# A change to a kernel

A Trainium2 kernel in raw Bass. Each change is traced through the code before it is run; then its result is given, and at the end why.

## The inputs

From the reference program:

~~~python
D_MODEL = 1024
BATCH = 1
SEQ = 512
DEPTH = 2
HEAD_DIM = 64
DIFF_HEADS = 4
DIFF_QK_W = DIFF_HEADS * 2 * HEAD_DIM
DIFF_V_W = DIFF_HEADS * 2 * HEAD_DIM
DIL_HEADS = 8
DIL_W = DIL_HEADS * HEAD_DIM
DIL_PATTERNS = ((128, 1), (512, 4), (2048, 16))
HGRN_HEADS = 4
HGRN_DK = 128
HGRN_DV = 128
HGRN_K_W = HGRN_HEADS * HGRN_DK
HGRN_V_W = HGRN_HEADS * HGRN_DV
HGRN_CHUNK = 64
N_BRANCH = 3
D_FF = 2816
Q_BLOCK = 128
NORM_EPS = 1e-6
N_ALIBI = DIFF_HEADS + DIL_HEADS
ALIBI_A_IDX = (0, 3, 6, 9)
ALIBI_B_IDX = (1, 2, 4, 5, 7, 8, 10, 11)
IN_SIZES = (DIFF_QK_W, DIFF_QK_W, DIFF_V_W, DIL_W, DIL_W, DIL_W,
            HGRN_K_W, HGRN_K_W, HGRN_K_W, HGRN_V_W, HGRN_V_W, N_BRANCH * D_MODEL)
D_IN = sum(IN_SIZES)
kernel_name = "hybrid_diffattn_dilated_hgrn2_gated_encoder"
_drawn_inputs = setup_inputs
def setup_inputs(seed: int = 0) -> dict:
    key = jax.random.key(seed)
    ks = jax.random.split(key, 24)
    f32 = jnp.float32
    dense = lambda k, shape, fan_in: jax.random.normal(k, shape, f32) * fan_in ** -0.5
    gain = lambda k, shape: 1.0 + 0.02 * jax.random.normal(k, shape, f32)
    return {
        "x": jax.random.normal(ks[0], (BATCH, SEQ, D_MODEL), f32),
        "ffn1_norm": gain(ks[1], (DEPTH, D_MODEL)),
        "ffn1_w_gate": dense(ks[2], (DEPTH, D_MODEL, D_FF), D_MODEL),
        "ffn1_w_up": dense(ks[3], (DEPTH, D_MODEL, D_FF), D_MODEL),
        "ffn1_w_down": dense(ks[4], (DEPTH, D_FF, D_MODEL), D_FF),
        "mix_norm": gain(ks[5], (DEPTH, D_MODEL)),
        "w_in": dense(ks[6], (DEPTH, D_MODEL, D_IN), D_MODEL),
        "diff_lambda_q1": 0.1 * jax.random.normal(ks[7], (DEPTH, HEAD_DIM), f32),
        "diff_lambda_k1": 0.1 * jax.random.normal(ks[8], (DEPTH, HEAD_DIM), f32),
        "diff_lambda_q2": 0.1 * jax.random.normal(ks[9], (DEPTH, HEAD_DIM), f32),
        "diff_lambda_k2": 0.1 * jax.random.normal(ks[10], (DEPTH, HEAD_DIM), f32),
        "diff_subln": gain(ks[11], (DEPTH, 2 * HEAD_DIM)),
        "hgrn_lower_bounds": 0.1 * jax.random.normal(ks[12], (DEPTH, HGRN_K_W), f32),
        "hgrn_norm": gain(ks[13], (DEPTH, HGRN_DV)),
        "w_branch_a": dense(ks[14], (DEPTH, DIFF_V_W, D_MODEL), DIFF_V_W),
        "w_branch_b": dense(ks[15], (DEPTH, DIL_W, D_MODEL), DIL_W),
        "w_branch_c": dense(ks[16], (DEPTH, HGRN_V_W, D_MODEL), HGRN_V_W),
        "w_out": dense(ks[17], (DEPTH, D_MODEL, D_MODEL), D_MODEL),
        "ffn2_norm": gain(ks[18], (DEPTH, D_MODEL)),
        "ffn2_w_gate": dense(ks[19], (DEPTH, D_MODEL, D_FF), D_MODEL),
        "ffn2_w_up": dense(ks[20], (DEPTH, D_MODEL, D_FF), D_MODEL),
        "ffn2_w_down": dense(ks[21], (DEPTH, D_FF, D_MODEL), D_FF),
        "final_norm": gain(ks[22], (D_MODEL,)),
    }
def setup_inputs(seed=0):
    import zlib
    import numpy as np
    out = dict(_drawn_inputs(seed))
    spreads = {}
    factors = {'ffn1_norm': 3.486,
     'diff_lambda_q2': 5.358,
     'diff_subln': 17.19,
     'hgrn_norm': 22.664,
     'ffn2_norm': 5.394,
     'final_norm': 7.98,
     'hgrn_lower_bounds': 3.149}
    for name, (base, spread) in spreads.items():
        noise = np.random.default_rng([zlib.crc32(name.encode()), seed]).standard_normal(out[name].shape)
        drawn = base * np.exp(spread * noise) if base else spread * noise
        out[name] = __import__('jax').numpy.asarray(drawn.astype(out[name].dtype))
    for name, factor in factors.items():
        out[name] = (out[name] * factor).astype(out[name].dtype)
    return out
~~~

## The kernel

This version passes the check below. Parts that the changes do not touch are left out, as marked.

~~~python
import concourse.bass as bass
from concourse import mybir
import numpy as np
F32 = mybir.dt.float32
F32R = mybir.dt.float32r
U8 = mybir.dt.uint8
BF16 = mybir.dt.bfloat16
ALU = mybir.AluOpType
ACT = mybir.ActivationFunctionType
AX = mybir.AxisListType
DEPTH, D, SEQ, DFF = 2, 1024, 512, 2816
P = 128
KD = D // P
KF = DFF // P
TT_ = SEQ // P
HALF = KF // 2
BRK = 512 // P
MB = KD + BRK
SLOT = MB * P
EPS = 1e-6
CS = 64
NC = SEQ // CS
LEVELS = (32, 16, 8, 4, 2, 1)
F_CAP = 43.6
SCALE = 64 ** -0.5
BASE = 1152
UW = 896
GU = (0, 136)
DN = (44, 180)
C_P1 = 60
# ... lines 31 to 35 left out
CH = 196
G_FFN1, G_MIX, G_FFN2, G_SUB, G_HG, LB, OMLB, NLAM, NPAR = 0, 8, 16, 24, 25, 26, 30, 34, 36
def build(nc, xT, wgu, wdn, wproj, wmerge, wout, gains, final_g, lb_raw, lam_in, ident_c, masks_c,
          bias_c, h_save, out):
    from contextlib import ExitStack
    ctx = ExitStack()
    with ctx:
        def at(name, words, offset, dt=F32):
            return nc.alloc_sbuf_tensor_at(name, [P, words], dt, offset=BASE + offset)
        def tiles(t, n=SEQ):
            return t[:, :].rearrange("p (a n) -> p a n", n=n)
        KB = 1024
# ... lines 48 to 50 left out
        x_hi = tiles(at("x_hi", KD * SEQ, 48 * KB, F32R))
        x_lo = tiles(at("x_lo", KD * SEQ, 64 * KB, F32R))
        HB = 80 * KB
        h = tiles(at("h", KD * SEQ, HB))
        ZB = 96 * KB
        zs = lambda s: ZB + 2 * KB * s
        z = tiles(at("z", 52 * SEQ, ZB))
        CB = zs(52)
        SB = CB + 6 * KB
        mask_f = tiles(at("mask_f", len(LEVELS) * P, zs(40)), P)
        act_hi = tiles(at("act_hi", KF * SEQ, zs(0), F32R))
        act_lo = tiles(at("act_lo", KF * SEQ, zs(22), F32R))
        silu_g = tiles(at("silu_g", 2 * SEQ, zs(44)))
        act_f = tiles(at("act_f", 2 * SEQ, zs(46)))
        x_f = tiles(at("x_f", 2 * SEQ, zs(48)))
        h_sq = tiles(at("h_sq", KD * SEQ, SB))
        ya_hi = tiles(at("ya_hi", 4 * SEQ, zs(0), F32R))
        ya_lo = tiles(at("ya_lo", 4 * SEQ, zs(5), F32R))
        yc_hi = tiles(at("yc_hi", 4 * SEQ, zs(10), F32R))
        yc_lo = tiles(at("yc_lo", 4 * SEQ, zs(15), F32R))
        yb_hi = tiles(at("yb_hi", 4 * SEQ, zs(24), F32R))
        yb_lo = tiles(at("yb_lo", 4 * SEQ, zs(28), F32R))
# ... lines 73 to 75 left out
        o_f = at("o_f", SEQ, zs(20))
        o_sq = at("o_sq", SEQ, zs(21))
        gate_t = at("gate_t", SEQ, zs(22))
        gated = at("gated", SEQ, zs(23))
        S = at("S", 8 * SEQ, HB)[:, :].rearrange("p (m t n) -> p m t n", m=2, n=SEQ)
# ... lines 81 to 100 left out
        AT_ = at("AT", 5 * SEQ, SB)
        AT = tiles(AT_)
        ATd = tiles(AT_, SEQ + P)[:, :, 0:P]
        i_tok = at("i_tok", SEQ, SB + 10 * KB)
        ho_f = at("ho_f", SEQ, SB + 12 * KB)
        ho_sq = at("ho_sq", SEQ, SB + 14 * KB)
        ident = at("ident", P, CB)
        ones = at("ones", P, CB + 512)
        masks = tiles(at("masks", len(LEVELS) * SEQ, CB + 1 * KB, U8))
        run_mask = at("run_mask", SEQ, CB + 4 * KB, BF16)
        par2 = at("par2", DEPTH * NPAR, CB + 5 * KB)
        small = at("small", 160, CB + 5 * KB + 320)
        par = small[:, 0:36]
        ms, rt, rs = small[:, 36:40], small[:, 40:44], small[:, 44:48]
        neg_max, p_sum, p_rs, p_c2 = small[:, 48:56], small[:, 56:64], small[:, 64:72], small[:, 72:76]
        lb_h = small[:, 76:78]
        tot, ttot = small[:, 80:96], small[:, 96:104]
        fin_g = small[:, 104:112]
        lbr, lbt, lamp = small[:, 112:120], small[:, 120:132], small[:, 132:152]
        bank = [ctx.enter_context(nc.psum_tensor(f"bank{b}", [P, SEQ], F32)) for b in range(8)]
        names = """x_in par_in const_in lo_done chunk_done prod_taken silu_done act_ready h_upd
            sq_ready n_stat n_ms n_rt n_rc n_bc xf_ready xhi_ready xn_ready h_saved h_back out_done
            pre_lam pre_exp par_ready gate_done
            hg_stage hg_it hg_itok hg_nf hg_ln hg_ar hg_kexp hg_rem hg_e hg_q64 hg_q128
            hg_og lv_sub lv_exp lv_mul lev_mm lev_taken od_mm od_taken hg_pv hg_sq hg_st hg_ms
            hg_rt hg_rc hg_bc hg_out out_ready gate_ready m_ready""".split()
        sem = {n: ctx.enter_context(nc.semaphore(n)) for n in names}
        raw_in = [ctx.enter_context(nc.semaphore(f"raw_in{s}")) for s in range(4)]
        att = {b: {n: ctx.enter_context(nc.semaphore(f"{n}_{b}")) for n in
                   "tbl stage vt vtok sc ttr exp pd tr pt pv osq st ms rt rc bc out".split()} for b in "ab"}
        X = type("Sems", (), sem)
        def loaded(l, base, i, c):
            return ((l * (CH // 4) + i) + ((base + c) // 4 + 1)) * 16
        block = ctx.enter_context(nc.Block())
        @block.sync
        def _(sp):
            sp.dma_start(small[:, 104:112], final_g[:, :]).then_inc(X.par_in, 16)
            sp.dma_start(h[:, :, :], xT.rearrange("(k p) n -> p k n", p=P)).then_inc(X.x_in, 16)
            def chunk(l, base, i, c, src, row, words):
                n = l * CH + (base + c) + i * 4
                sp.wait_ge(X.lo_done, n + 1)
                sp.dma_start(raw[:, c, 0:words], src[bass.ds(row, 1), :, :].rearrange("a p n -> (a p) n"))\
                    .then_inc(raw_in[c], 16)
            def ffn(l, s):
                with sp.Fori(0, KF // 2) as i:
                    for c in range(4):
                        chunk(l, GU[s], i, c, wgu, l * 88 + i * 4 + (44 * s + c), D)
                with sp.Fori(0, KD // 2) as i:
                    for c in range(4):
                        chunk(l, DN[s], i, c, wdn, l * 32 + i * 4 + (16 * s + c), HALF * P)
            with sp.Fori(0, DEPTH) as l:
                ffn(l, 0)
                with sp.Fori(0, 9) as i:
                    for c in range(4):
                        chunk(l, C_P1, i, c, wproj, l * 44 + i * 4 + c, D)
                with sp.Fori(0, 4) as i:
                    chunk(l, C_P3, i, 0, wproj, l * 44 + i * 2 + 36, D)
                    chunk(l, C_P3, i, 1, wmerge, l * 24 + i * 2, SLOT)
                    chunk(l, C_P3, i, 2, wproj, l * 44 + i * 2 + 37, D)
                    chunk(l, C_P3, i, 3, wmerge, l * 24 + i * 2 + 1, SLOT)
                with sp.Fori(0, 4) as i:
                    for c in range(4):
                        chunk(l, C_P4, i, c, wmerge, l * 24 + i * 4 + (8 + c), SLOT)
                with sp.Fori(0, 2) as i:
                    for c in range(4):
                        chunk(l, C_P6, i, c, wout, l * 8 + i * 4 + c, D)
                ffn(l, 1)
            for k in range(KD):
                sp.wait_ge(X.out_ready, k + 1)
                sp.dma_start(out[k * P:(k + 1) * P, :], h_sq[:, k, :]).then_inc(X.out_done, 16)
            sp.wait_ge(X.out_done, 16 * KD)
        @block.gpsimd
        def _(pool):
            pool.sem_inc(X.lo_done, 4)
            def split(l, base, i, c, words):
                n = l * CH + (base + c) + i * 4
                pool.wait_ge(raw_in[c], loaded(l, base, i, c))
                pool.wait_ge(X.chunk_done, n + 1)
                pool.nop(nofuse=True)
                w, hi, lo = raw[:, c, 0:words], w_hi[:, c % 2, 0:words], w_lo[:, c % 2, 0:words]
                nc.gpsimd.tensor_scalar(hi, w, 1.0, 0.0, ALU.mult, ALU.add)
                pool.drain()
                nc.gpsimd.tensor_tensor(lo, w, hi.bitcast(F32), ALU.subtract).then_inc(X.lo_done, 1)
            def ffn(l, s):
                with pool.Fori(0, KF // 2) as i:
                    for c in range(4):
                        split(l, GU[s], i, c, D)
                with pool.Fori(0, KD // 2) as i:
                    for c in range(4):
                        split(l, DN[s], i, c, HALF * P)
            with pool.Fori(0, DEPTH) as l:
                ffn(l, 0)
                with pool.Fori(0, 9) as i:
                    for c in range(4):
                        split(l, C_P1, i, c, D)
                with pool.Fori(0, 4) as i:
                    for c in range(4):
                        split(l, C_P3, i, c, SLOT if c % 2 else D)
                with pool.Fori(0, 4) as i:
                    for c in range(4):
                        split(l, C_P4, i, c, SLOT)
                with pool.Fori(0, 2) as i:
                    for c in range(4):
                        split(l, C_P6, i, c, D)
                ffn(l, 1)
        @block.tensor
        def _(pe):
# ... lines 208 to 210 left out
            mm = nc.tensor.matmul
            def block_products(dst, c, blocks, xh, xl, start, stop):
                for b, k in blocks:
                    w1, w2 = w_hi[:, c % 2, b * P:(b + 1) * P], w_lo[:, c % 2, b * P:(b + 1) * P]
                    first, last = start and b == blocks[0][0], stop and b == blocks[-1][0]
                    mm(dst[:, :], w1, xh(k), start=first, stop=False)
                    mm(dst[:, :], w1, xl(k), start=False, stop=False)
                    m = mm(dst[:, :], w2, xh(k), start=False, stop=last)
                return m
            def weights(l, base, i, c, lag):
                n = l * CH + (base + c) + i * 4
                pe.wait_ge(X.lo_done, n + 5)
                if lag:
                    pe.wait_ge(X.prod_taken, n + 5 - lag)
            def phase_start(l, base):
                pe.wait_ge(X.prod_taken, l * CH + base + 4)
                pe.nop(nofuse=True)
            xh, xl = (lambda k: x_hi[:, k, :]), (lambda k: x_lo[:, k, :])
            def product(l, base, i, c, dst, lag=4):
                weights(l, base, i, c, lag)
                block_products(dst, c, [(k, k) for k in range(KD)], xh, xl, True, True)\
                    .then_inc(X.chunk_done, 1)
            def merge(l, base, i, c, gate_bank, branch_bank, yh, yl):
                weights(l, base, i, c, 2)
                block_products(gate_bank, c, [(k, k) for k in range(KD)], xh, xl, True, True)
                block_products(branch_bank, c, [(KD + k, k) for k in range(BRK)],
                               lambda k: yh[:, k, :], lambda k: yl[:, k, :], True, True)\
                    .then_inc(X.chunk_done, 1)
            def token_sums(sq_tile, n, dst):
                for t in range(TT_):
                    for k in range(n):
                        m = mm(dst[:, t:t + 1], sq_tile(k)[:, t * P:(t + 1) * P], ones[:, 0:1],
                               start=(k == 0), stop=(k == n - 1))
                return m
            def spread(dst):
                for t in range(TT_):
                    m = mm(dst[:, t * P:(t + 1) * P], rs[:, t:t + 1].broadcast_to([P, P]), ident[:, :],
                           start=True, stop=True)
                return m
            def norm(nu):
                pe.wait_ge(X.sq_ready, nu * KD + KD)
                token_sums(lambda k: h_sq[:, k, :], KD, bank[7]).then_inc(X.n_stat, 1)
                pe.wait_ge(X.n_rc, nu + 1)
                spread(bank[6]).then_inc(X.n_bc, 1)
            def ffn(l, s):
                phase_start(l, GU[s])
                with pe.Fori(0, KF // 2) as i:
                    for c in range(4):
                        weights(l, GU[s], i, c, 4)
                        for k in range(KD):
                            if c == 0:
                                pe.wait_ge(X.xn_ready, l * 24 + (16 * s + k + 1))
                            m = block_products(bank[c], c, [(k, k)], xh, xl, k == 0, k == KD - 1)
                        m.then_inc(X.chunk_done, 1)
                with pe.Fori(0, KD // 2) as i:
                    for c in range(4):
                        weights(l, DN[s], i, c, 0 if c % 2 else 4)
                        pe.wait_ge(X.act_ready, l * 44 + (22 * s + (HALF, KF)[c % 2]))
                        block_products(bank[c - c % 2], c, [(k, (c % 2) * HALF + k) for k in range(HALF)],
                                       lambda k: act_hi[:, k, :], lambda k: act_lo[:, k, :],
                                       c % 2 == 0, c % 2 == 1).then_inc(X.chunk_done, 1)
            def transposes(dst, src):
                for b in range(4):
                    m = nc.tensor.transpose(dst[:, b * P:(b + 1) * P], src[:, b * P:(b + 1) * P], ident[:, :])
                return m
            def scores(a, u):
                pe.wait_ge(a["out"], u + 1)
                pe.wait_ge(a["stage"], u + 1)
                transposes(bank[6], v_st).then_inc(a["vt"], 1)
                for g in range(8):
                    m, t = divmod(g, 4)
                    if g >= 2:
                        pe.wait_ge(a["ttr"], u * 8 + (g - 1) + 1)
                    r = slice(64 * m, 64 * m + 64)
                    mm(bank[4 + g % 2][:, :], q_st[r, t * P:(t + 1) * P], k_st[r, :], start=True, stop=True)\
                        .then_inc(a["sc"], 1)
            pe.wait_ge(X.const_in, 32)
            pe.wait_ge(X.pre_lam, 1)
            mm(bank[7][:, 0:4], ones[0:64, :], lamp[0:64, 8:12], start=True, stop=True).then_inc(X.pre_exp, 1)
            with pe.Fori(0, DEPTH) as l:
                norm(l * 3)
                ffn(l, 0)
                norm(l * 3 + 1)
                phase_start(l, C_P1)
                pe.wait_ge(X.xn_ready, l * 24 + 16)
                pe.nop(nofuse=True)
                for c in range(4):
                    product(l, C_P1, 0, c, bank[c])
                sl = lambda t: slice(t * P, (t + 1) * P)
                def level(u, n, lhs, rhs):
                    pe.wait_ge(X.lev_taken, u * 8 + (n + 1))
                    b = bank[4 + n % 2]
                    for t in range(TT_):
                        m = mm(b[:, sl(t)], lhs[:, sl(t)], rhs[:, sl(t)], start=True, stop=True)
                    m.then_inc(X.lev_mm, 1)
                with pe.Fori(0, 4) as i:
                    u = l * 4 + i
                    product(l, C_P2, i * 2, 0, bank[0])
                    pe.wait_ge(X.hg_stage, u + 1)
                    transposes(bank[6], hi_st).then_inc(X.hg_it, 1)
# ... lines 311 to 323 left out
                    for a in range(4):
# ... lines 325 to 332 left out
                        if a == 1:
                            product(l, C_P2, i * 2, 2, bank[2])
                    for j in range(len(LEVELS)):
                        pe.wait_ge(X.lv_mul, u * 6 + (j + 1) + 1)
                        level(u, j + 2, qkl[j % 2][:, 1, :], qkl[j % 2][:, 0, :])
                        if j in (1, 2, 3):
                            product(l, C_P2, i * 2, j + 2, bank[(j + 2) % 4])
                    pe.wait_ge(X.od_taken, u * 4 + 4)
                    pe.wait_ge(X.lev_taken, u * 8 + 10)
                    for a in range(4):
                        m = mm(bank[6][:, :], i_tok[:, sl(a)], AT[:, a, :], start=(a == 0), stop=(a == 3))
                    m.then_inc(X.hg_pv, 1)
                    product(l, C_P2, i * 2, 6, bank[2])
                    pe.wait_ge(X.hg_sq, u + 1)
                    token_sums(lambda k: ho_sq[:, :], 1, bank[7]).then_inc(X.hg_st, 1)
                    product(l, C_P2, i * 2, 7, bank[3])
                    pe.wait_ge(X.hg_rc, u + 1)
                    spread(bank[7]).then_inc(X.hg_bc, 1)
                A = att["a"]
                phase_start(l, C_P3)
                pe.wait_ge(X.hg_out, l * 4 + 4 + 1)
                pe.nop(nofuse=True)
                with pe.Fori(0, 4) as i:
                    u = l * 4 + i
                    scores(A, u)
                    product(l, C_P3, i, 0, bank[0], lag=2)
                    merge(l, C_P3, i, 1, bank[2], bank[3], yc_hi, yc_lo)
                    pe.wait_ge(A["vtok"], u + 1)
                    for t in range(TT_):
# ... lines 362 to 364 left out
                        transposes(bank[6 + t % 2], S[:, 0, t, :]).then_inc(A["tr"], 1)
                    product(l, C_P3, i, 2, bank[1], lag=2)
                    pe.wait_ge(A["pt"], u * 4 + 4)
                    for k in range(TT_):
                        m = mm(bank[4][:, :], v_tok[:, k * P:(k + 1) * P], pT_a[:, k, :],
                               start=(k == 0), stop=(k == TT_ - 1))
                    m.then_inc(A["pv"], 1)
                    merge(l, C_P3, i, 3, bank[2], bank[3], yc_hi, yc_lo)
                    pe.wait_ge(A["osq"], u + 1)
                    token_sums(lambda k: o_sq[:, :], 1, bank[5]).then_inc(A["st"], 1)
                    pe.wait_ge(A["rc"], u + 1)
                    spread(bank[7]).then_inc(A["bc"], 1)
                B = att["b"]
                phase_start(l, C_P4)
                pe.wait_ge(A["out"], l * 4 + 4 + 1)
                pe.nop(nofuse=True)
                with pe.Fori(0, 2) as i:
                    for r in range(2):
# ... lines 383 to 408 left out
                with pe.Fori(0, 2) as i:
                    for c in range(4):
                        weights(l, C_P6, i, c, 4)
                        block_products(bank[c], c, [(k, k) for k in range(KD)], lambda k: m_hi[:, k, :],
                                       lambda k: m_lo[:, k, :], True, True).then_inc(X.chunk_done, 1)
                norm(l * 3 + 2)
                ffn(l, 1)
            norm(DEPTH * 3)
        @block.scalar
        def _(act):
            A_ = nc.scalar.activation
            act.dma_start(ident[:, :], ident_c[:, :]).then_inc(X.const_in, 16)
            act.dma_start(mask_f[:, :, :], masks_c.rearrange("p (j n) -> p j n", n=P)).then_inc(X.const_in, 16)
            act.dma_start(par2[:, :].rearrange("p (l c) -> p l c", l=DEPTH)[:, :, 0:26], gains[:, :, :])\
                .then_inc(X.par_in, 16)
            act.dma_start(lbr, lb_raw[:, :]).then_inc(X.par_in, 16)
            act.dma_start(lamp[0:64, 0:8], lam_in[:, :]).then_inc(X.par_in, 16)
            act.wait_ge(X.pre_exp, 1)
            act.wait_ge(X.pre_lam, 2)
            A_(lamp[:, 12:16], bank[7][:, 0:4], ACT.Exp)
            A_(lbt[:, 0:8], lbr, ACT.Exp)
            act.drain().then_inc(X.pre_exp, 1)
            def norm(nu):
                for k in range(KD):
                    act.wait_ge(X.h_upd, nu * KD + (k + 1))
                    A_(h_sq[:, k, :], h[:, k, :], ACT.Square).then_inc(X.sq_ready, 1)
                act.wait_ge(X.n_ms, nu + 1)
                A_(rt, ms, ACT.Sqrt).then_inc(X.n_rt, 1)
            def halves(nx):
                for k in range(KD):
                    act.wait_ge(X.xf_ready, nx * KD + (k + 1))
                    A_(x_hi[:, k, :], x_f[:, k % 2, :], ACT.Copy).then_inc(X.xhi_ready, 1)
            def ffn(l, s):
                with act.Fori(0, KF // 2) as i:
                    for v in range(2):
                        n = l * CH + (GU[s] + 2 * v) + i * 4
                        act.wait_ge(X.chunk_done, n + 3)
                        act.wait_ge(X.prod_taken, n + 2)
                        A_(silu_g[:, v, :], bank[2 * v][:, :], ACT.Silu).then_inc(X.silu_done, 1)
            def take(l, base, i, c, slot):
                n = l * CH + (base + c) + i * 4
                act.wait_ge(X.chunk_done, n + 3)
                act.nop(nofuse=True)
                A_(z[:, bass.ds(slot, 1), :].rearrange("p a n -> p (a n)"), bank[c % 4][:, :], ACT.Copy)\
                    .then_inc(X.prod_taken, 1)
            def gate(l, base, i, c, b, count):
                n = l * CH + (base + c) + i * 4
                act.wait_ge(X.chunk_done, n + 3)
                act.wait_ge(X.gate_done, count + 1)
                A_(gate_t[:, :], bank[b][:, :], ACT.Tanh, scale=0.5).then_inc(X.gate_ready, 1)
            def stage(dst, slot):
                return A_(dst[:, :], z[:, bass.ds(slot, 1), :].rearrange("p a n -> p (a n)"), ACT.Copy)
            def attention_in(a, u, tables, qkv):
# ... lines 462 to 470 left out
                act.wait_ge(a["vt"], u + 1)
                A_(v_tok[:, :], bank[6][:, :], ACT.Copy).then_inc(a["vtok"], 1)
                for g in range(8):
                    act.wait_ge(a["ttr"], u * 8 + (g + 1) + 1)
                    A_(S[:, g // 4, g % 4, :], S[:, g // 4, g % 4, :], ACT.Exp, bias=neg_max[:, g:g + 1],
                       scale=-1.0, accum_out=p_sum[:, g:g + 1]).then_inc(a["exp"], 1)
            def p_columns(a, u, n, g, dst):
                t = g % 4
                act.wait_ge(a["tr"], u * n + (g + 1))
                A_(dst[:, :, t * P:(t + 1) * P], bank[6 + g % 2][:, :].rearrange("p (k n) -> p k n", n=P),
                   ACT.Copy).then_inc(a["pt"], 1)
            with act.Fori(0, DEPTH) as l:
# ... lines 483 to 486 left out
                halves(l * 3 + 1)
                act.wait_ge(X.xn_ready, l * 24 + 16)
                act.dma_start(h_save.rearrange("(k p) n -> p k n", p=P), h[:, :, :]).then_inc(X.h_saved, 16)
                for c in range(4):
                    take(l, C_P1, 0, c, 5 * c)
                def lv(u, j):
                    act.wait_ge(X.lv_sub, u * 6 + (j + 1))
                    A_(xy[j % 2][:, :, :], xy[j % 2][:, :, :], ACT.Exp).then_inc(X.lv_exp, 1)
                def head_start(i, u, taken):
                    act.wait_ge(X.prod_taken, taken)
                    act.wait_ge(X.lv_mul, u * 6 + 1)
                    act.nop(nofuse=True)
# ... lines 499 to 507 left out
                    act.wait_ge(X.hg_ar, u + 1)
                    A_(kk[:, :, :], nf[:, :, :], ACT.Exp).then_inc(X.hg_kexp, 1)
                def head_exps(u):
                    act.wait_ge(X.hg_rem, u + 1)
                    A_(qk64[:, 0:2, :], run[:, :, :], ACT.Exp)
                    A_(qk64[:, 2:4, :], qk64[:, 2:4, :], ACT.Exp)
                    act.drain().then_inc(X.hg_e, 1)
                    lv(u, 0)
                    lv(u, 1)
                def head(i, last):
                    u = l * 4 + i
                    act.wait_ge(X.hg_it, u + 1)
                    A_(i_tok[:, :], bank[6][:, :], ACT.Copy).then_inc(X.hg_itok, 1)
                    take(l, C_P2, i * 2, 0, i + 20)
                    take(l, C_P2, i * 2, 1, i + 1)
# ... lines 523 to 550 left out
                    act.wait_ge(X.hg_ms, u + 1)
                    A_(rt, ms, ACT.Sqrt).then_inc(X.hg_rt, 1)
                    take(l, C_P2, i * 2, 7, i + 32)
                head_start(0, l * 4, l * CH + (C_P1 + 4 + 4))
# ... lines 555 to 558 left out
                A = att["a"]
                act.wait_ge(X.hg_out, l * 4 + 4 + 1)
                act.wait_ge(X.prod_taken, l * CH + (C_P3 + 4))
                act.nop(nofuse=True)
                with act.Fori(0, 4) as i:
# ... lines 564 to 574 left out
                    act.wait_ge(A["ms"], u + 1)
                    A_(rt, ms, ACT.Sqrt).then_inc(A["rt"], 1)
                B = att["b"]
                act.wait_ge(A["out"], l * 4 + 4 + 1)
                act.wait_ge(X.prod_taken, l * CH + (C_P4 + 4))
                act.nop(nofuse=True)
                with act.Fori(0, 2) as i:
# ... lines 582 to 601 left out
        def _(dve):
            V = nc.vector
# ... lines 604 to 608 left out
            V.memset(run_mask[:, :], 1.0)
            dve.wait_ge(X.par_in, 64)
            V.tensor_tensor(lamp[0:64, 8:10], lamp[0:64, 0:2], lamp[0:64, 2:4], ALU.mult)
            V.tensor_tensor(lamp[0:64, 10:12], lamp[0:64, 4:6], lamp[0:64, 6:8], ALU.mult)
# ... lines 613 to 625 left out
            for l in range(DEPTH):
# ... lines 627 to 630 left out
                else:
                    V.tensor_tensor(par2[:, p0 + LB:p0 + LB + 4], lbt[:, 4:8], lbt[:, 8:12], ALU.mult)
                V.tensor_scalar(par2[:, p0 + NLAM:p0 + NLAM + 1], lamp[:, 16 + l:17 + l], -lam_init, None, ALU.add)
                V.tensor_scalar(par2[:, p0 + G_SUB:p0 + G_SUB + 1], par2[:, p0 + G_SUB:p0 + G_SUB + 1],
                                1.0 - lam_init, None, ALU.mult)
# ... lines 636 to 638 left out
            for l in range(DEPTH):
                p0 = l * NPAR
                V.tensor_scalar(par2[:, p0 + OMLB:p0 + OMLB + 4], par2[:, p0 + LB:p0 + LB + 4],
                                -1.0, 1.0, ALU.mult, ALU.add)
            V.memset(par2[:, NLAM + 1:NLAM + 2], 0.0)
            V.memset(par2[:, NPAR + NLAM + 1:NPAR + NLAM + 2], 0.0)
            dve.drain()
            dve.wait_ge(X.x_in, 16)
            dve.sem_inc(X.h_upd, KD)
            dve.wait_ge(X.const_in, 32)
            V.tensor_copy(masks[:, :, :].rearrange("p j (a n) -> p j a n", n=P),
                          mask_f[:, :, :].rearrange("p j (a n) -> p j a n", a=1)
                          .broadcast_to([P, len(LEVELS), TT_, P]))
            dve.drain()
            def inverse_rms(width, stat, done_ms, rt_in, done_rc, nu, ready):
                dve.wait_ge(ready, nu + 1)
                V.tensor_scalar(ms, stat[:, 0:4], 1.0 / width, EPS, ALU.mult, ALU.add).then_inc(done_ms, 1)
                dve.wait_ge(rt_in, nu + 1)
                V.reciprocal(rs, rt).then_inc(done_rc, 1)
            def norm(nu, g0):
                inverse_rms(D, bank[7], X.n_ms, X.n_rt, X.n_rc, nu, X.n_stat)
                dve.wait_ge(X.n_bc, nu + 1)
                for k in range(KD + 1):
                    if k < KD:
                        V.scalar_tensor_tensor(x_f[:, k % 2, :], h[:, k, :], par[:, g0 + k:g0 + k + 1],
                                               bank[6][:, :], ALU.mult, ALU.mult).then_inc(X.xf_ready, 1)
                    if k >= 1:
                        dve.wait_ge(X.xhi_ready, nu * KD + k)
                        V.tensor_tensor(x_lo[:, k - 1, :], x_f[:, (k - 1) % 2, :],
                                        x_hi[:, k - 1, :].bitcast(F32), ALU.subtract)
                        dve.drain().then_inc(X.xn_ready, 1)
            def ffn(l, s):
                with dve.Fori(0, KF // 2) as i:
                    for v in range(2):
                        n = l * CH + (GU[s] + 2 * v + 1) + i * 4
                        f = i * 2 + v
                        dve.wait_ge(X.chunk_done, n + 3)
                        dve.wait_ge(X.silu_done, l * 44 + i * 2 + (22 * s + v + 1))
                        V.tensor_tensor(act_f[:, v, :], silu_g[:, v, :], bank[2 * v + 1][:, :], ALU.mult)
                        dve.drain().then_inc(X.prod_taken, 2)
                        hi = act_hi[:, bass.ds(f, 1), :].rearrange("p a n -> p (a n)")
                        lo = act_lo[:, bass.ds(f, 1), :].rearrange("p a n -> p (a n)")
                        V.tensor_copy(hi, act_f[:, v, :])
                        dve.drain()
                        V.tensor_tensor(lo, act_f[:, v, :], hi.bitcast(F32), ALU.subtract)
                        dve.drain().then_inc(X.act_ready, 1)
                with dve.Fori(0, KD // 2) as i:
                    for v in range(2):
                        n = l * CH + (DN[s] + 2 * v + 1) + i * 4
                        dve.wait_ge(X.chunk_done, n + 3)
                        hj = h[:, bass.ds(i * 2 + v, 1), :].rearrange("p a n -> p (a n)")
                        V.scalar_tensor_tensor(hj, bank[2 * v][:, :], 0.5, hj, ALU.mult, ALU.add)\
                            .then_inc(X.h_upd, 1)
                        dve.drain().then_inc(X.prod_taken, 2)
            def take(l, base, i, c, b, slot):
                n = l * CH + (base + c) + i * 4
                dve.wait_ge(X.chunk_done, n + 3)
                dve.nop(nofuse=True)
                V.tensor_copy(z[:, bass.ds(slot, 1), :].rearrange("p a n -> p (a n)"), bank[b][:, :])\
                    .then_inc(X.prod_taken, 1)
            def gated_sum(l, base, i, c, b, count, j, how):
                dve.wait_ge(X.gate_ready, count + 1)
                dve.wait_ge(X.chunk_done, l * CH + (base + c + 3) + i * 4)
                mj = merged[:, bass.ds(j, 1), :].rearrange("p a n -> p (a n)")
                dst = mj if how == "first" else gated[:, :]
                V.scalar_tensor_tensor(dst, gate_t[:, :], 1.0, bank[b][:, :], ALU.add, ALU.mult)
                dve.drain().then_inc(X.prod_taken, 1)
                if how == "first":
                    dve.sem_inc(X.gate_done, 1)
                    return
                V.tensor_tensor(mj if how == "more" else gated[:, :], gated[:, :], mj, ALU.add)
                dve.drain().then_inc(X.gate_done, 1)
                if how == "last":
                    mh = m_hi[:, bass.ds(j, 1), :].rearrange("p a n -> p (a n)")
                    ml = m_lo[:, bass.ds(j, 1), :].rearrange("p a n -> p (a n)")
                    V.tensor_scalar(mh, gated[:, :], 0.5, None, ALU.mult)
                    dve.drain()
                    V.scalar_tensor_tensor(ml, gated[:, :], 0.5, mh.bitcast(F32), ALU.mult, ALU.subtract)
                    dve.drain()
# ... lines 718 to 731 left out
            def split(hi, lo, src):
                V.tensor_copy(hi, src)
                dve.drain()
                V.tensor_tensor(lo, src, hi.bitcast(F32), ALU.subtract)
            tile_of = lambda t, j: t[:, bass.ds(j, 1), :].rearrange("p a n -> p (a n)")
            with dve.Fori(0, DEPTH) as l:
# ... lines 738 to 746 left out
                def halves_of(t, m):
                    return t.rearrange("p (b s m) -> p b s m", s=2, m=m)
                def level_sub(j):
                    m = LEVELS[j]
                    nb = SEQ // (2 * m)
                    x, y = halves_of(xy[j % 2][:, 0, :], m), halves_of(xy[j % 2][:, 1, :], m)
                    rf, rb = halves_of(run[:, 0, :], m), halves_of(run[:, 1, :], m)
                    cf = rf[:, :, 0, m - 1:m].broadcast_to([P, nb, m])
                    cb = rb[:, :, 1, 0:1].broadcast_to([P, nb, m])
                    V.tensor_tensor(x[:, :, 1, :], rf[:, :, 1, :], cf, ALU.subtract)
                    V.tensor_tensor(y[:, :, 0, :], cf, rf[:, :, 0, :], ALU.subtract)
                    V.tensor_tensor(x[:, :, 0, :], rb[:, :, 0, :], cb, ALU.subtract)
                    V.tensor_tensor(y[:, :, 1, :], cb, rb[:, :, 1, :], ALU.subtract)
                    dve.drain().then_inc(X.lv_sub, 1)
                def level_mul(u, j):
                    m = LEVELS[j]
                    dve.wait_ge(X.lv_exp, u * 6 + (j + 1))
                    dve.wait_ge(X.lev_mm, u * 8 + (j + 1))
                    e, o = xy[j % 2], qkl[j % 2]
                    V.tensor_tensor(o[:, 0, :], e[:, 0, :], hq[:, :], ALU.mult)
                    for s in range(2):
                        V.tensor_tensor(halves_of(o[:, 1, :], m)[:, :, s, :], halves_of(e[:, 1, :], m)[:, :, s, :],
                                        halves_of(kk[:, s, :], m)[:, :, s, :], ALU.mult)
                    dve.drain().then_inc(X.lv_mul, 1)
                def level_take(u, j):
                    dve.wait_ge(X.lev_mm, u * 8 + (j + 3))
                    dve.nop(nofuse=True)
                    V.copy_predicated(ATd, masks[:, j, :].rearrange("p (a n) -> p a n", n=P),
                                      bank[4 + j % 2][:, :].rearrange("p (a n) -> p a n", n=P))
                    dve.drain().then_inc(X.lev_taken, 1)
                def head_gates(i, u, taken):
                    dve.wait_ge(X.prod_taken, taken)
                    dve.nop(nofuse=True)
                    f2 = z[:, 0:10, :].rearrange("p (d a) n -> p d a n", d=2)[:, :, bass.ds(i, 1), :]\
# ... lines 781 to 803 left out
                def head_decays(u):
                    dve.wait_ge(X.hg_stage, u + 1)
                    dve.wait_ge(X.hg_e, u + 1)
                    V.tensor_copy(tot[:, 0:8], rc(qk64[:, 0, :])[:, :, CS - 1])
                    V.tensor_copy(tot[:, 8:16], rc(qk64[:, 1, :])[:, :, 0])
                    dve.drain()
                    V.tensor_tensor(qk64[:, 0:2, :], qk64[:, 0:2, :],
                                    hq[:, :].rearrange("p (a n) -> p a n", a=1).broadcast_to([P, 2, SEQ]), ALU.mult)
                    V.tensor_tensor(qk64[:, 2:4, :], qk64[:, 2:4, :], kk[:, :, :], ALU.mult)
                    tv = tot.rearrange("p (a s) -> p a s", s=2)
                    V.tensor_tensor(ttot, tv[:, :, 0], tv[:, :, 1], ALU.mult)
                    dve.drain().then_inc(X.hg_q64, 1)
# ... lines 816 to 867 left out
                A = att["a"]
                with dve.Fori(0, 4) as i:
# ... lines 870 to 875 left out
                    for t in range(TT_):
                        V.scalar_tensor_tensor(S[:, 0, t, :], S[:, 1, t, :], p_c2[:, t:t + 1], S[:, 0, t, :],
                                               ALU.mult, ALU.add).then_inc(A["pd"], 1)
                    take(l, C_P3, i, 0, 0, i + 36)
                    gated_sum(l, C_P3, i, 1, 3, l * 24 + i * 2, i * 2, "first")
# ... lines 881 to 889 left out
                B = att["b"]
# ... lines 891 to 900 left out
                        dve.drain().then_inc(B["out"], 1)
                        gated_sum(l, C_P4, i, 2 * r + 1, 3, l * 24 + i * 4 + (9 + 2 * r), i * 4 + 2 * r + 1, "more")
                with dve.Fori(0, 2) as i:
                    for c in range(4):
                        gated_sum(l, C_P5, i, c, 2 * (c % 2) + 1, l * 24 + i * 4 + (16 + c), i * 4 + c, "last")
                dve.drain().then_inc(X.m_ready, 1)
                dve.wait_ge(X.h_back, l * 16 + 16)
                dve.nop(nofuse=True)
                with dve.Fori(0, 2) as i:
                    for c in range(4):
                        dve.wait_ge(X.chunk_done, l * CH + (C_P6 + c + 3) + i * 4)
                        hj = tile_of(h, i * 4 + c)
                        V.tensor_tensor(hj, bank[c][:, :], hj, ALU.add).then_inc(X.h_upd, 1)
                        dve.drain().then_inc(X.prod_taken, 1)
                norm(l * 3 + 2, G_FFN2)
                ffn(l, 1)
            nu = DEPTH * 3
            inverse_rms(D, bank[7], X.n_ms, X.n_rt, X.n_rc, nu, X.n_stat)
            dve.wait_ge(X.n_bc, nu + 1)
            for k in range(KD):
                V.scalar_tensor_tensor(h_sq[:, k, :], h[:, k, :], fin_g[:, k:k + 1], bank[6][:, :],
                                       ALU.mult, ALU.mult).then_inc(X.out_ready, 1)
def alibi_tables():
    n = 12
    slopes = np.exp2(np.float32(-8.0) * np.arange(1, n + 1, dtype=np.float32) / np.float32(n)).astype(np.float32)
    d = np.arange(UW)[None, :] - 384 - np.arange(P)[:, None]
    dist = np.abs(d)
    count = np.zeros(d.shape, np.int64)
    for window, dilation in ((128, 1), (512, 4), (2048, 16)):
        count += (dist % dilation == 0) & (dist // dilation <= window // (2 * dilation))
    ln_count = np.where(count > 0, np.log(np.maximum(count, 1)), -1e30)
    out = np.zeros((n, P, UW), np.float32)
    for row, s in enumerate((0, 3, 6, 9, 1, 2, 4, 5, 7, 8, 10, 11)):
        b = (-slopes[s] * dist.astype(np.float32)).astype(np.float64)
        out[row] = ((b + (ln_count if row >= 4 else 0)) / SCALE).astype(np.float32)
    return out
def level_masks():
    s, t = np.arange(P)[:, None], np.arange(P)[None, :]
    rows = [((s // (2 * m) == t // (2 * m)) & (s // m != t // m)) for m in LEVELS]
    return np.concatenate(rows, axis=1).astype(np.float32)
def kernel(**inputs):
# ... lines 942 to 944 left out
    def blocks(w, cols):
        k, n = w.shape
        b = w.reshape(k // P, P, n // P, P).transpose(2, 1, 0, 3)
        return b[cols]
    def chunks(w, cols):
        b = blocks(w, cols)
        return b.reshape(b.shape[0], P, -1)
# ... lines 952 to 982 left out
    aps = [nc.dram_tensor("in_" + k, v.shape, mybir.dt.from_np(v.dtype), kind="ExternalInput").ap()
           for k, v in arrays.items()]
    h_save = nc.dram_tensor("h_save", (D, SEQ), F32, kind="Internal").ap()
    out = nc.dram_tensor("out_T", (D, SEQ), F32, kind="ExternalOutput").ap()
# ... lines 987 to 990 left out
~~~

## The check

Each version is built for the chip and then run in the instruction-level simulator with its race detector on. The run must end, and the outputs must be finite and agree with the reference within bounds. A version can fail by a data race, a semaphore race, a deadlock, NaN or inf, wrong values, a read of memory that it has not written, or a refusal by the build. The simulator fills memory that was never written with NaN and refuses most reads of bytes that still belong to an earlier tile. The race detector takes semaphore waits and drains, with what follows from them, as order. Queue order serves between TensorE's matmuls and transposes, except in the row-tile case below; on another engine it does not order a compute instruction's write after an earlier compute instruction's read, whatever the distance. It also counts as data races, when nothing orders them, two engines on one PSUM bank and 32-partition quadrant, reads included; two matmuls from different row tiles of one tiling mode into one bank and quadrant; and two Pool instructions in which different Q7 cores both read or both write the same 16 partitions, the cores being counted from each operand's start partition. A wait on an engine's compute instruction covers its earlier compute instructions. Most reads of SBUF or PSUM bytes last written under another tensor's name are refused, padding included.

## Change 1, to the kernel above

~~~diff
--- before.py
+++ after.py
@@ -63,7 +63,9 @@
         silu_g = tiles(at("silu_g", 2 * SEQ, zs(44)))
         act_f = tiles(at("act_f", 2 * SEQ, zs(46)))
         x_f = tiles(at("x_f", 2 * SEQ, zs(48)))
-        h_sq = tiles(at("h_sq", KD * SEQ, SB))
+        h_out = tiles(at("h_out", KD * SEQ, SB))
+        h_sq = tiles(at("h_sq", 2 * SEQ, SB + 10 * KB))
+        sq_sum = at("sq_sum", SEQ, SB + 14 * KB)
         ya_hi = tiles(at("ya_hi", 4 * SEQ, zs(0), F32R))
         ya_lo = tiles(at("ya_lo", 4 * SEQ, zs(5), F32R))
         yc_hi = tiles(at("yc_hi", 4 * SEQ, zs(10), F32R))
@@ -114,17 +116,19 @@
         ms, rt, rs = small[:, 36:40], small[:, 40:44], small[:, 44:48]
         neg_max, p_sum, p_rs, p_c2 = small[:, 48:56], small[:, 56:64], small[:, 64:72], small[:, 72:76]
         lb_h = small[:, 76:78]
+        warm = small[:, 78:79]
         tot, ttot = small[:, 80:96], small[:, 96:104]
         fin_g = small[:, 104:112]
         lbr, lbt, lamp = small[:, 112:120], small[:, 120:132], small[:, 132:152]
         bank = [ctx.enter_context(nc.psum_tensor(f"bank{b}", [P, SEQ], F32)) for b in range(8)]
-        names = """x_in par_in const_in lo_done chunk_done prod_taken silu_done act_ready h_upd
+        names = """par_in sq_added const_in lo_done chunk_done prod_taken silu_done act_ready h_upd
             sq_ready n_stat n_ms n_rt n_rc n_bc xf_ready xhi_ready xn_ready h_saved h_back out_done
             pre_lam pre_exp par_ready gate_done
             hg_stage hg_it hg_itok hg_nf hg_ln hg_ar hg_kexp hg_rem hg_e hg_q64 hg_q128
             hg_og lv_sub lv_exp lv_mul lev_mm lev_taken od_mm od_taken hg_pv hg_sq hg_st hg_ms
             hg_rt hg_rc hg_bc hg_out out_ready gate_ready m_ready""".split()
         sem = {n: ctx.enter_context(nc.semaphore(n)) for n in names}
+        x_in = [ctx.enter_context(nc.semaphore(f"x_in{q}")) for q in range(4)]
         raw_in = [ctx.enter_context(nc.semaphore(f"raw_in{s}")) for s in range(4)]
         att = {b: {n: ctx.enter_context(nc.semaphore(f"{n}_{b}")) for n in
                    "tbl stage vt vtok sc ttr exp pd tr pt pv osq st ms rt rc bc out".split()} for b in "ab"}
@@ -134,8 +138,10 @@
         block = ctx.enter_context(nc.Block())
         @block.sync
         def _(sp):
+            for q in range(4):
+                sp.dma_start(h[:, 2 * q:2 * q + 2, :], xT.rearrange("(k p) n -> p k n", p=P)[:, 2 * q:2 * q + 2, :])\
+                    .then_inc(x_in[q], 16)
             sp.dma_start(small[:, 104:112], final_g[:, :]).then_inc(X.par_in, 16)
-            sp.dma_start(h[:, :, :], xT.rearrange("(k p) n -> p k n", p=P)).then_inc(X.x_in, 16)
             def chunk(l, base, i, c, src, row, words):
                 n = l * CH + (base + c) + i * 4
                 sp.wait_ge(X.lo_done, n + 1)
@@ -167,7 +173,7 @@
                 ffn(l, 1)
             for k in range(KD):
                 sp.wait_ge(X.out_ready, k + 1)
-                sp.dma_start(out[k * P:(k + 1) * P, :], h_sq[:, k, :]).then_inc(X.out_done, 16)
+                sp.dma_start(out[k * P:(k + 1) * P, :], h_out[:, k, :]).then_inc(X.out_done, 16)
             sp.wait_ge(X.out_done, 16 * KD)
         @block.gpsimd
         def _(pool):
@@ -230,17 +236,21 @@
                 weights(l, base, i, c, lag)
                 block_products(dst, c, [(k, k) for k in range(KD)], xh, xl, True, True)\
                     .then_inc(X.chunk_done, 1)
+            def first_product(l, base, i, normed):
+                weights(l, base, i, 0, 4)
+                for k in range(KD):
+                    pe.wait_ge(X.xn_ready, normed + (k + 1))
+                    m = block_products(bank[0], 0, [(k, k)], xh, xl, k == 0, k == KD - 1)
+                m.then_inc(X.chunk_done, 1)
             def merge(l, base, i, c, gate_bank, branch_bank, yh, yl):
                 weights(l, base, i, c, 2)
                 block_products(gate_bank, c, [(k, k) for k in range(KD)], xh, xl, True, True)
                 block_products(branch_bank, c, [(KD + k, k) for k in range(BRK)],
                                lambda k: yh[:, k, :], lambda k: yl[:, k, :], True, True)\
                     .then_inc(X.chunk_done, 1)
-            def token_sums(sq_tile, n, dst):
+            def token_sums(sq, dst):
                 for t in range(TT_):
-                    for k in range(n):
-                        m = mm(dst[:, t:t + 1], sq_tile(k)[:, t * P:(t + 1) * P], ones[:, 0:1],
-                               start=(k == 0), stop=(k == n - 1))
+                    m = mm(dst[:, t:t + 1], sq[:, t * P:(t + 1) * P], ones[:, 0:1], start=True, stop=True)
                 return m
             def spread(dst):
                 for t in range(TT_):
@@ -248,20 +258,18 @@
                            start=True, stop=True)
                 return m
             def norm(nu):
-                pe.wait_ge(X.sq_ready, nu * KD + KD)
-                token_sums(lambda k: h_sq[:, k, :], KD, bank[7]).then_inc(X.n_stat, 1)
+                pe.wait_ge(X.sq_added, nu * KD + KD)
+                token_sums(sq_sum, bank[7]).then_inc(X.n_stat, 1)
                 pe.wait_ge(X.n_rc, nu + 1)
                 spread(bank[6]).then_inc(X.n_bc, 1)
             def ffn(l, s):
                 phase_start(l, GU[s])
                 with pe.Fori(0, KF // 2) as i:
                     for c in range(4):
-                        weights(l, GU[s], i, c, 4)
-                        for k in range(KD):
-                            if c == 0:
-                                pe.wait_ge(X.xn_ready, l * 24 + (16 * s + k + 1))
-                            m = block_products(bank[c], c, [(k, k)], xh, xl, k == 0, k == KD - 1)
-                        m.then_inc(X.chunk_done, 1)
+                        if c == 0:
+                            first_product(l, GU[s], i, l * 24 + 16 * s)
+                        else:
+                            product(l, GU[s], i, c, bank[c])
                 with pe.Fori(0, KD // 2) as i:
                     for c in range(4):
                         weights(l, DN[s], i, c, 0 if c % 2 else 4)
@@ -292,9 +300,8 @@
                 ffn(l, 0)
                 norm(l * 3 + 1)
                 phase_start(l, C_P1)
-                pe.wait_ge(X.xn_ready, l * 24 + 16)
-                pe.nop(nofuse=True)
-                for c in range(4):
+                first_product(l, C_P1, 0, l * 24 + 8)
+                for c in range(1, 4):
                     product(l, C_P1, 0, c, bank[c])
                 sl = lambda t: slice(t * P, (t + 1) * P)
                 def level(u, n, lhs, rhs):
@@ -344,7 +351,7 @@
                     m.then_inc(X.hg_pv, 1)
                     product(l, C_P2, i * 2, 6, bank[2])
                     pe.wait_ge(X.hg_sq, u + 1)
-                    token_sums(lambda k: ho_sq[:, :], 1, bank[7]).then_inc(X.hg_st, 1)
+                    token_sums(ho_sq, bank[7]).then_inc(X.hg_st, 1)
                     product(l, C_P2, i * 2, 7, bank[3])
                     pe.wait_ge(X.hg_rc, u + 1)
                     spread(bank[7]).then_inc(X.hg_bc, 1)
@@ -371,7 +378,7 @@
                     m.then_inc(A["pv"], 1)
                     merge(l, C_P3, i, 3, bank[2], bank[3], yc_hi, yc_lo)
                     pe.wait_ge(A["osq"], u + 1)
-                    token_sums(lambda k: o_sq[:, :], 1, bank[5]).then_inc(A["st"], 1)
+                    token_sums(o_sq, bank[5]).then_inc(A["st"], 1)
                     pe.wait_ge(A["rc"], u + 1)
                     spread(bank[7]).then_inc(A["bc"], 1)
                 B = att["b"]
@@ -431,7 +438,10 @@
             def norm(nu):
                 for k in range(KD):
                     act.wait_ge(X.h_upd, nu * KD + (k + 1))
-                    A_(h_sq[:, k, :], h[:, k, :], ACT.Square).then_inc(X.sq_ready, 1)
+                    if k >= 2:
+                        act.wait_ge(X.sq_added, nu * KD + (k - 1))
+                    A_(h_sq[:, k % 2, :], h[:, k, :], ACT.Square).then_inc(X.sq_ready, 1)
+                A_(warm, ones[:, 0:1], ACT.Sqrt)
                 act.wait_ge(X.n_ms, nu + 1)
                 A_(rt, ms, ACT.Sqrt).then_inc(X.n_rt, 1)
             def halves(nx):
@@ -643,8 +653,17 @@
             V.memset(par2[:, NLAM + 1:NLAM + 2], 0.0)
             V.memset(par2[:, NPAR + NLAM + 1:NPAR + NLAM + 2], 0.0)
             dve.drain()
-            dve.wait_ge(X.x_in, 16)
-            dve.sem_inc(X.h_upd, KD)
+            V.memset(sq_sum[:, :], 0.0)
+            dve.drain()
+            def add_square(v, tile):
+                dve.wait_ge(X.sq_ready, tile + 1)
+                V.tensor_tensor(sq_sum[:, :], h_sq[:, v, :], sq_sum[:, :], ALU.add)
+                dve.drain().then_inc(X.sq_added, 1)
+            for k in range(KD):
+                if k % 2 == 0:
+                    dve.wait_ge(x_in[k // 2], 16)
+                    dve.sem_inc(X.h_upd, 2)
+                add_square(k % 2, k)
             dve.wait_ge(X.const_in, 32)
             V.tensor_copy(masks[:, :, :].rearrange("p j (a n) -> p j a n", n=P),
                           mask_f[:, :, :].rearrange("p j (a n) -> p j a n", a=1)
@@ -657,6 +676,7 @@
                 V.reciprocal(rs, rt).then_inc(done_rc, 1)
             def norm(nu, g0):
                 inverse_rms(D, bank[7], X.n_ms, X.n_rt, X.n_rc, nu, X.n_stat)
+                V.memset(sq_sum[:, :], 0.0)
                 dve.wait_ge(X.n_bc, nu + 1)
                 for k in range(KD + 1):
                     if k < KD:
@@ -690,6 +710,7 @@
                         V.scalar_tensor_tensor(hj, bank[2 * v][:, :], 0.5, hj, ALU.mult, ALU.add)\
                             .then_inc(X.h_upd, 1)
                         dve.drain().then_inc(X.prod_taken, 2)
+                        add_square(v, l * 24 + i * 2 + (8 + 16 * s + v))
             def take(l, base, i, c, b, slot):
                 n = l * CH + (base + c) + i * 4
                 dve.wait_ge(X.chunk_done, n + 3)
@@ -912,13 +933,14 @@
                         hj = tile_of(h, i * 4 + c)
                         V.tensor_tensor(hj, bank[c][:, :], hj, ALU.add).then_inc(X.h_upd, 1)
                         dve.drain().then_inc(X.prod_taken, 1)
+                        add_square(c % 2, l * 24 + i * 4 + (16 + c))
                 norm(l * 3 + 2, G_FFN2)
                 ffn(l, 1)
             nu = DEPTH * 3
             inverse_rms(D, bank[7], X.n_ms, X.n_rt, X.n_rc, nu, X.n_stat)
             dve.wait_ge(X.n_bc, nu + 1)
             for k in range(KD):
-                V.scalar_tensor_tensor(h_sq[:, k, :], h[:, k, :], fin_g[:, k:k + 1], bank[6][:, :],
+                V.scalar_tensor_tensor(h_out[:, k, :], h[:, k, :], fin_g[:, k:k + 1], bank[6][:, :],
                                        ALU.mult, ALU.mult).then_inc(X.out_ready, 1)
 def alibi_tables():
     n = 12
~~~

### Trace

1. The diff, in order.
   - Layout: `h_sq` shrinks from 8 tiles at `SB` to 2 tiles at `SB + 10 * KB`. `h_out` takes the 8 tiles at `SB`. `sq_sum`, one tile, goes to `SB + 14 * KB`.
   - `warm` is `small[:, 78:79]`. Semaphore `x_in` becomes four, and `sq_added` is new.
   - sync: four loads of two tiles each into `h`; the final store reads `h_out`.
   - TensorE: `first_product` is new; `token_sums` takes one tile; `norm` waits on `sq_added` and reads `sq_sum`; `ffn` and `C_P1` use `first_product`.
   - ScalarE: `norm` rotates `h_sq` over two slots and adds a `warm` Sqrt.
   - VectorE: initial memset of `sq_sum`, `add_square`, an opening loop, a memset in `norm`, `add_square` in the down loop and in the `C_P6` loop, and the output into `h_out`.

2. Load of `h`. Quarter q lands in tiles 2q and 2q+1 and adds 16 to its own `x_in[q]`. VectorE waits `x_in[k // 2]` for 16 at k = 0, 2, 4, 6 and then does `dve.sem_inc(X.h_upd, 2)`. ScalarE at nu = 0 waits `h_upd` for k+1, so tiles 0 and 1 are read after 2, and tiles 6 and 7 after 8. The Trainium skill states for DMA that only the full 16 on a semaphore means the data landed, and that in-flight transfers should not share one. One semaphore per quarter meets that.

3. Could the opening loop deadlock? VectorE at k = 0 publishes `h_upd` = 2, then waits `sq_ready` for 1. ScalarE needs only `h_upd` 1 for square 0 and `h_upd` 2 for square 1. Square 2 needs `h_upd` 3 and `sq_added` ≥ 1. VectorE adds tiles 0 and 1, giving `sq_added` = 2, then publishes 4. At k = 7 ScalarE needs `sq_added` ≥ 6 (tile 5 added), which VectorE gives before it needs square 7. The loop advances to 8 on both semaphores.

4. Slot reuse in `h_sq`. Square k overwrites the slot of tile k−2; the wait `nu * KD + (k - 1)` is exactly the count after tile k−2 is added, and that increment sits on the drain. Squares 0 and 1 of a later norm follow `act.wait_ge(X.n_ms, nu + 1)` of the norm before, which VectorE gives after `n_stat`, after all eight adds. Closed.

5. Tile indices. First down loop: `l * 24 + i * 2 + (8 + v)` runs 8..15 for l = 0, matching nu = 1. `C_P6`: `i * 4 + (16 + c)` runs 16..23, nu = 2. Second down loop: 24 + i·2 + v runs 24..31, nu = 3. The TensorE wait `nu * KD + KD` reaches 8, 16, 24, 32. Slots: v, c % 2 and k % 2 agree with ScalarE's k % 2. The counts agree.

6. `first_product`. It waits on weights, then on `xn_ready` at `normed + 1` up to `+ 8`. For `C_P1`, l = 0: 9..16, whose last value is the removed wait's 16; products c = 1..3 follow it in TensorE's queue. For `GU[1]`: l·24+16+1 up to +8, as before. The `stop` falls at k = 7 and the start at k = 0, so the bank 0 group is one accumulation.

7. `warm` reads `ones[:, 0:1]`. The setup of `ones` is in left-out lines, but TensorE already reads it after `pre_lam`, and ScalarE waits `pre_lam` for 2 before any norm. `warm` is column 78, between `lb_h` (76:78) and `tot` (80:96). It is a plain activation, SBUF to SBUF.

8. `sq_sum` around norm 0. VectorE zeroes it, drains, adds eight tiles with a drain each. TensorE sums it per token and increments `n_stat`. VectorE waits `n_stat` in `inverse_rms`, so `V.memset(sq_sum[:, :], 0.0)` follows TensorE's reads. The drains in `norm` separate the memset from the adds in the first down loop. No other named tensor on `sq_sum`'s bytes is used in the feed-forward, so norm 1 reads sums 8..15 under the name `sq_sum`. Fine as far as norm 1.

9. `sq_sum` from norm 1 to norm 2. Norm 1 also does the memset of `sq_sum`, and then the mixer runs before the `C_P6` adds. Do the bytes stay untouched? `sq_sum` is `SEQ` words at `SB + 14 * KB`: bytes SB+14336 to SB+16384. The unchanged layout has `ho_sq = at("ho_sq", SEQ, SB + 14 * KB)`: the same offset and the same 2048 bytes.

10. Is `ho_sq` written in that interval? TensorE runs `pe.wait_ge(X.hg_sq, u + 1)` and then `token_sums(ho_sq, bank[7])` once per head, four heads per layer. The writer's line is in a left-out part, but the read of `ho_sq` needs a write under that name, each head having its own square signalled by `hg_sq`. So the memset's zeros are replaced by the squares of head outputs, u = 0..3 for l = 0, all between norm 1 and `C_P6`.

11. Is `sq_sum` cleared again before its next read? Its writers in the whole diff are the opening memset, the memset in VectorE's `norm`, and `add_square`. Norm 2's memset comes after its `inverse_rms`, hence after the adds. The `C_P6` loop begins with `hj` and `prod_taken`, then `add_square(c % 2, l * 24 + i * 4 + (16 + c))`, with no clear before. At l = 0, i = 0, c = 0 the instruction `V.tensor_tensor(sq_sum[:, :], h_sq[:, v, :], sq_sum[:, :], ALU.add)` reads 2048 bytes last written as `ho_sq`. The check refuses such a read. Even if it were allowed, each partition's sum would start from the last head's squares and norm 2 would have a false mean square.

12. Does a race come first on those bytes? VectorE's memset in norm 1 precedes the `x_lo` drains and `xn_ready`, on which the products feeding the heads wait, so the `ho_sq` write comes later. VectorE's `C_P6` adds follow the heads' statistics, which follow TensorE's reads of `ho_sq` through `hg_st`. The printed chain orders these accesses.

13. The rest. `h_sq` shares bytes with `i_tok` and `ho_f`, but ScalarE writes each `h_sq` slot before VectorE reads it, so no foreign read arises there. `h_out` covers `h_sq` and `sq_sum`; it is written after the last `n_bc`, when those are consumed, and each tile is written before its store.

14. Forecast. Semaphore counts, rotation and the split load hold up. The fault certain on every schedule is the first `C_P6` add of layer 0 reading `sq_sum` over bytes last written as `ho_sq`. The run should stop there with a refused read; wrong values would be the consequence only if the read were let through.

Verdict before the run: it reads memory that it has not written, or goes out of bounds (chance of passing: 3 in 100).

### Result

The version read memory that it had not written, or went out of bounds.

~~~text
RuntimeError: Attempt to read data for sbuf tensor sq_sum_64 (id: 21) accessed memory that's potentially conflicting with
  - v_tok_86 (line 44, 
~~~

## Trying a fix

Step 11 found the read: `add_square` in `C_P6` meets `sq_sum` without its zeros. The message, cut after line 44, names `v_tok_86` rather than `ho_sq`, so `v_tok`, likely at overlapping bytes, was written after the heads. The repair must clear `sq_sum` after the mixer, before these adds.

~~~diff
--- before.py
+++ after.py
@@ -928,4 +928,6 @@
                 dve.wait_ge(X.h_back, l * 16 + 16)
                 dve.nop(nofuse=True)
+                V.memset(sq_sum[:, :], 0.0)
+                dve.drain()
                 with dve.Fori(0, 2) as i:
                     for c in range(4):
~~~

The memset rewrites all of `sq_sum` under its own name, and the drain precedes the first add. TensorE's last `v_tok` reads precede the `C_P5` products whose `chunk_done` VectorE has already awaited, and earlier VectorE work is drained. No semaphore count or byte total changes. The remaining risk is an unseen user of these bytes during `C_P6`, or a later fault hidden by the stop; both look small. Chance of passing: 87 in 100.

The patched version passed the check.

The run confirms that the clear before the `C_P6` adds closes the fault; the patched version was not run on a chip. It cures the fault and keeps the whole change. The memset in `norm` stays, though norm 1's zeros are overwritten unused. The order that the fix relies on, `v_tok` reads before the `C_P5` products, rests partly on left-out TensorE lines.

## Why change 1 failed

The deciding rule is the check's: most reads of SBUF or PSUM bytes last written under another tensor's name are refused, and the add's read of `sq_sum` is one of them. Before the change ScalarE wrote each `h_sq` tile under that name in the same norm that read it, and TensorE began each sum with `start=(k == 0)`, so no zeros had to outlive the mixer. By the code a chip would be harmed: the sum for norm 2 would start in part from attention data, giving a wrong mean square.

The trace in hindsight. The forecast's verdict was right. Steps 9 and 10 decided it, with step 11's finding that no clear comes between: the same bytes are reused between norm 1 and the `C_P6` adds. Step 11's "2048 bytes last written as `ho_sq`" is false: by the message, bytes there belonged to `v_tok`, which the attention after the heads writes. Steps 11 and 14 share this, and step 11's "last head's squares" falls in part with it. Step 10 rested on left-out lines for the writer of `ho_sq`, and `v_tok`'s placement is left out, so the overlap with it could not be read from the code.

To carry over. When an accumulator is placed over reused SBUF bytes and zeroed right after its last use, list every tensor that overlaps those bytes and is in use before the next add; the zeroing, or a first write in its place, must be ordered after their last write and last read.
